# Two-layer modulated trunk mixing sparse attention and retention, with gated projections

A Trainium2 kernel in Tile, and a series of changes to it. Each change is traced through the code, then its result is given.

The input arrives transposed, so each of the 16 tiles `X[k]` holds 128 features of 512 tokens. `start` squares them on ScalarE and sums the squares with `tt` and on TensorE for `rstd`. `mod_add` reduces blocks of `wmod` on VectorE into columns of `MD`, and from these `make_h`, `make_h0` and `make_hh` build each `h` tile as a high and a low part. Weight chunks are loaded by DMA into `wf`, split into `wh` and `wl`, and multiplied by `chunk_mm` with three matmuls per tile and `k` into PSUM tiles of the tags `px` and `pj`, which the evacuation functions read. The `WORK` loop interleaves these matmuls with modulation steps and bias units; the order between engines follows from which tiles each instruction reads and writes and from the slot counts: 28 for `g`, three per `ring` tag, four each for `px` and `pj`.

## The inputs

The reference program's inputs, by name, type and shape:

~~~text
x: float32 [1, 512, 2048]
c: float32 [1, 2048]
positions: int32 [1, 512]
rel_bias: float32 [32, 8]
norm_gain: float32 [2, 2048]
w_mod: float32 [2, 2048, 6144]
b_mod: float32 [2, 6144]
w_in: float32 [2, 2048, 7504]
q_norm_gain: float32 [2, 128]
k_norm_gain: float32 [2, 128]
ret_norm_gain: float32 [2, 1024]
w_out: float32 [2, 2048, 2048]
~~~

## The kernel

This version passes the check below. Parts that the changes do not touch are left out, as marked.

~~~python
import math
from collections import deque
from contextlib import ExitStack
import numpy as np
import concourse.bass as bass
import concourse.tile as tile
from concourse import mybir
from concourse._compat import with_exitstack
F32 = mybir.dt.float32
F32R = mybir.dt.float32r
BF = mybir.dt.bfloat16
I32 = mybir.dt.int32
AF = mybir.ActivationFunctionType
OP = mybir.AluOpType
PSUM = bass.MemoryType.PSUM
DRAM = bass.MemoryType.DRAM
AX = mybir.AxisListType
P = 128
T = 512
NB = T // P
D = 2048
KT = D // P
DEPTH = 2
HA = 8
HB = 8
N_IN = 7504
QA, KA, VA, GA, QI, KI, WI, QB, KB, VB, GB = (
    0, 1024, 1152, 1280, 2304, 3328, 3392, 3408, 4432, 5456, 6480)
EPS = 1e-6
NEG = -1e30
REPL = -3e38
TOPK = 128
TI = T - TOPK
GBUFS = 28
QC = 256
W12, W11, W22, S3, S1, S2, S4 = range(7)
SEVEN = [("P1", W11, "B11"), ("P6", S2, "T2"), ("P7", S3, "T3"), ("P5", S1, "T1"),
         ("P2", W12, "B21"), ("P4", W22, "T4"), ("P3", S4, "B22")]
BUD = 4.0
MWBUFS = 2
MODN = [{"QA": 0.5, "GA": 1.0, "GB": 1.5, "OUT": 1.65}, {"QK": 0.5, "GA": 1.0}]
DEBUG = False
PLAN = [("S", 0, 0), ("E", 0, 0, 2, 0), ("S", 0, 1), ("E", 0, 0, 2, 1), ("E", 1, 0, 2),
        ("E", 2, 0, 2), ("E", 3, 0, 2), ("E", 4, 0, 3), ("E", 5, 0, 3), ("S", 1), ("E", 6, 0, 4), ("E", 7, 0, 4),
        ("E", 0, 2, 6), ("E", 1, 2, 6), ("S", 2), ("E", 2, 2, 8), ("E", 3, 2, 8), ("S", 3),
        ("S", 4), ("E", 6, 4, 12), ("E", 7, 4, 12), ("S", 5), ("E", 4, 3, 12), ("E", 5, 3, 12), ("S", 6), ("S", 7)]
NE = 8
EARLY = [max(it[3] for it in PLAN if it[0] == "E" and it[1] == i) for i in range(NE)]
FREE = (2, 3, 4)
RMOD = 4.0
RBIAS, KBIAS = 6.0, 3
REST = [(0, 2, k) for k in range(16)] + [(1, q, k) for k in range(16) for q in (0, 1)] + [(1, 2, k) for k in range(16)]
HVA = 2
M0AHEAD = 4
MX0 = 2
WA, WS, WL = 24, 4, 8
C_ID, C_C, C_CAUS, C_INV, C_THR, C_BLK, C_ONE, C_END = 0, 128, 144, 272, 273, 274, 278, 406
C_BM, C_NG, C_RG, C_QG, C_KG, C_RB, C_RS, C_TOP, C_ALL = 406, 502, 534, 550, 552, 554, 562, 570, 571
def shape_constants():
    cst = np.zeros((P, C_END), np.float32)
    cst[:, C_ID:C_ID + P] = np.eye(P, dtype=np.float32)
    q = np.arange(P)
    cst[:, C_CAUS:C_CAUS + P] = np.where(q[None, :] <= q[:, None], 0.0, NEG)
    half = 64
    inv = np.power(10000.0, -np.arange(half, dtype=np.float64) / half).astype(np.float32)
    cst[:, C_INV] = np.concatenate([inv, inv])
    thr = [-3e38] + [float(r) for r in range(1, 17)]
    for k in range(1, 16):
        thr.append(float(math.ceil(16.0 * 2.0 ** (3.0 * k / 16.0) - 1e-9)))
    cst[:, C_THR] = -np.tile((np.array(thr, np.float64) - 0.5).astype(np.float32), 4)
    for t in range(4):
        cst[32 * t:32 * t + 32, C_BLK + t] = 1.0
    cst[:, C_ONE:C_ONE + P] = 1.0
    dec = np.zeros((HB, P, T), np.float32)
    f = np.arange(T)[None, :] - np.arange(P)[:, None]
    for h in range(HB):
        lg = math.log1p(-2.0 ** (-5.0 - h))
        dec[h] = np.where(f >= 0, np.exp(lg * np.maximum(f, 0)) * P ** -0.5, 0.0)
    dec = np.concatenate([dec, dec[:, :, :256], np.zeros((HB, P, P), np.float32), dec[:, :, :P]], axis=2)
    return cst, dec
def laid_out(host):
    cst, dec = shape_constants()
    prm = np.zeros((P, C_ALL - C_END), np.float32)
    def put(c0, rows):
        prm[:, c0 - C_END:c0 - C_END + rows.shape[0]] = rows.T
    cst[:, C_C:C_C + KT] = host["c"].reshape(KT, P).T
    put(C_BM, host["b_mod"].reshape(DEPTH * 3 * KT, P))
    put(C_NG, host["norm_gain"].reshape(DEPTH * KT, P))
    put(C_RG, host["ret_norm_gain"].reshape(DEPTH * HB, P))
    put(C_QG, host["q_norm_gain"])
    put(C_KG, host["k_norm_gain"])
    rel = host["rel_bias"]
    put(C_RB, np.tile(rel, (4, 1)).T)
    put(C_RS, np.tile(np.concatenate([np.zeros_like(rel[:1]), rel[:31]]), (4, 1)).T)
    put(C_TOP, np.tile(rel[31], 16)[None])
    seq = [(0, q, k) for k in range(KT) for q in (0, 1)] + REST
    mod = np.stack([host["w_mod"][l][:, q * D + P * k:q * D + P * (k + 1)].T for l, q, k in seq])
    return {"xt": np.ascontiguousarray(host["x"].reshape(T, D).T), "positions": host["positions"].reshape(T),
            "wmod": mod, "w_in": host["w_in"], "w_out": host["w_out"],
            "const": np.concatenate([cst, prm], axis=1), "decay": dec}
class Group:
    def __init__(self, W, cols, kper, kind, nt, act, evac, pool="pj", pre=None, post=None, name="", kr=(0, KT), t0=0):
        self.W, self.cols, self.kper, self.kind, self.nt = W, cols, kper, kind, nt
        self.act, self.evac, self.pool, self.pre, self.post, self.name = act, evac, pool, pre, post, name
        self.N = sum(w for _, w in cols)
        self.k0, self.k1 = kr
        self.t0 = t0
        self.nch = (self.k1 - self.k0) // kper
        self.ps = None
        self.by_ch = {}
@with_exitstack
def hybrid_trunk(ctx, tc, xt, positions, wmod, w_in, w_out, cst_d, dec_d, out):
    nc = tc.nc
    arena = ctx.enter_context(tc.tile_pool(name="arena", bufs=1))
    ring = ctx.enter_context(tc.tile_pool(name="ring", bufs=3))
    gen = ctx.enter_context(tc.tile_pool(name="gen", bufs=GBUFS))
    small = ctx.enter_context(tc.tile_pool(name="small", bufs=1))
    psum = ctx.enter_context(tc.tile_pool(name="psum", bufs=4, space=PSUM))
    dram = ctx.enter_context(tc.tile_pool(name="dram", bufs=1, space=DRAM))
# ... lines 120 to 124 left out
    ts = nc.vector.tensor_scalar
    dma = nc.sync.dma_start
    adma = nc.scalar.dma_start
    def G(name, dt=F32):
        return gen.tile([P, T], dt, name=name, tag="g")
    def gen_mw(name, dt=F32):
        return gen.tile([P, D], dt, name=name, tag="mw", bufs=MWBUFS)
    def MW():
        return gen_mw("mw")
    def PX(name):
        return psum.tile([P, T], F32, name=name, tag="px")
    def A(i, name, dt=F32):
        return arena.tile([P, T], dt, name=name, tag=f"A{i}")
    def sm(name, n, tag=None, bufs=1, dt=F32):
        return small.tile([P, n], dt, name=name, tag=tag or name, bufs=bufs)
    def f(a):
        return a.bitcast(F32)
    def transposed(o, i, idn):
        nc.tensor.transpose(o, i, idn)
    cst = sm("cst", C_ALL)
    posi = gen.tile([P, T], I32, name="posi", tag="g")
# ... lines 146 to 155 left out
    xs_d = [xt.rearrange("(k p) t -> k p t", p=P), dram.tile([KT, P, T], F32, name="xs1")]
    bias_d = dram.tile([NB, P, HA, T], F32, name="bias_d")
# ... lines 158 to 160 left out
    def bm(l, o, n):
        return cst[:, C_BM + 3 * KT * l + o:C_BM + 3 * KT * l + o + n]
    def ng(l, o, n):
        return cst[:, C_NG + KT * l + o:C_NG + KT * l + o + n]
    MD = [sm(f"md{l}", 3 * KT) for l in range(DEPTH)]
    MB = [sm(f"mb{l}", 3 * KT) for l in range(DEPTH)]
    for l in range(DEPTH):
# ... lines 168 to 170 left out
        nc.vector.tensor_copy(MB[l][:, 2 * KT:], bm(l, 2 * KT, KT))
    def mod_col(l, q, k):
        n = 2 * k + q if q < 2 else 2 * KT + k
        return MD[l][:, n:n + 1]
    tasks = deque()
    flags = set()
    def spawn(g):
        tasks.append(g)
# ... lines 179 to 192 left out
    def need(flag):
        n = 0
        while flag not in flags:
            n += 1
            assert n < 10000 and tasks, flag
            fill(1e9)
        if n:
            print("drained for", flag, n)
# ... lines 201 to 204 left out
    def seven_load(t, g, ch):
        w, col = g.W, g.cols[0][0]
        row = 2 * ch * P * D + col
        for o, at, gap in ((0, QC, P * D - QC), (2 * QC, 0, P * D + QC)):
            dma(t[:, o:o + 2 * QC].rearrange("p (b c) -> p b c", c=QC),
                bass.AP(tensor=w.tensor, offset=w.offset + row + at, ap=[[D, P], [gap, 2], [1, QC]]))
    def seven_hi(i):
        if "sum" not in seven:
            seven["sum"] = sm("wsum", D, tag="cb")
        w, s = wf[i], seven["sum"][:, i % 2 * 1024:(i % 2 + 1) * 1024]
        h = ring.tile([P, 1024], F32R, name="wh", tag="wh")
        act(h[:, :3 * QC], w[:, QC:], AF.Copy)
        tt(s[:, :2 * QC].rearrange("p (b c) -> p b c", c=QC), w[:, :QC].unsqueeze(1).to_broadcast([P, 2, QC]),
           w[:, 2 * QC:].rearrange("p (b c) -> p b c", c=QC), op=OP.subtract)
        tt(s[:, 2 * QC:3 * QC], w[:, 2 * QC:3 * QC], s[:, QC:2 * QC], op=OP.subtract)
        tt(s[:, 3 * QC:], w[:, QC:2 * QC], s[:, 2 * QC:3 * QC], op=OP.subtract)
        if i % 3 < 2:
            t = gen_mw("ws", F32R)
# ... lines 223 to 228 left out
    def seven_lo(i):
        h, s, pieces = whl[i]
        lo = ring.tile([P, 1024], F32R, name="wl", tag="wl")
        tt(lo[:, :3 * QC], wf.pop(i)[:, QC:], f(h[:, :3 * QC]), op=OP.subtract)
        for sh, sl, c in pieces:
            tt(sl, s[:, c], f(sh), op=OP.subtract)
        def part(q):
            if q < 3:
                return h[:, q * QC:(q + 1) * QC], lo[:, q * QC:(q + 1) * QC]
            c0 = (q - 3) * QC
            sh, sl, c = next(p for p in pieces if p[2].start <= c0 < p[2].stop)
            o = c0 - c.start
            return sh[:, o:o + QC], sl[:, o:o + QC]
        whl[i] = h, lo, part
    def load_chunk(i):
        g, ch = stream[i]
        t = G("wf") if i in FREE else ring.tile([P, 1024], F32, name="wf", tag="wf")
        if g.kind == "7":
            seven_load(t, g, ch)
            wf[i] = t
            return
        v = t[:, :g.kper * g.N].rearrange("p (k n) -> p k n", n=g.N)
        o = 0
        for c0, w in g.cols:
            src = g.W[(g.k0 + ch * g.kper) * P:(g.k0 + (ch + 1) * g.kper) * P, c0:c0 + w]
            dma(v[:, :, o:o + w], src.rearrange("(k p) n -> p k n", p=P))
            o += w
        wf[i] = t
    def split_hi(i):
        g, ch = stream[i]
# ... lines 259 to 262 left out
        h = G("wh", F32R) if i in FREE else ring.tile([P, 1024], F32R, name="wh", tag="wh")
        act(h[:, :n], wf[i][:, :n], AF.Copy)
        whl[i] = h
    def split_lo(i):
# ... lines 267 to 271 left out
        lo = G("wl", F32R) if i in FREE else ring.tile([P, 1024], F32R, name="wl", tag="wl")
        tt(lo[:, :n], wf.pop(i)[:, :n], f(whl[i][:, :n]), op=OP.subtract)
        whl[i] = (whl[i], lo)
    def ahead(nd, ns, nh=0):
        while st["dma"] < min(nd, len(stream)):
            load_chunk(st["dma"])
            st["dma"] += 1
        while st["hi"] < min(max(ns, nh), len(stream)):
            split_hi(st["hi"])
            st["hi"] += 1
            if st["split"] < ns:
                split_lo(st["split"])
                st["split"] += 1
        while st["split"] < min(ns, len(stream)):
            split_lo(st["split"])
            st["split"] += 1
# ... lines 288 to 310 left out
    def chunk_mm(i, only=None, late=None):
        g, ch = stream[i]
        if g.ps is None:
            g.ps = [psum.tile([P, T], F32, name=f"pj{n}", tag=g.pool) for n in range(g.nt)]
        end = only is None or only == g.kper - 1
        last = end and ch == g.nch - 1
        wh, wl = whl.pop(i) if end else whl[i]
        for n in range(g.nt):
            for kk in range(g.kper) if only is None else (only,):
                k = g.k0 + ch * g.kper + kk
                ah, al = g.act(k)
                s0, s1 = k == g.k0, k == g.k1 - 1
                if g.kind == "t":
                    o = kk * g.N + n * P
                    q, ah, al = g.ps[n][:, :T - g.t0], ah[:, g.t0:], al[:, g.t0:]
                    mm(q, wh[:, o:o + P], ah, start=s0, stop=False)
                    mm(q, wh[:, o:o + P], al, start=False, stop=False)
                    mm(q, wl[:, o:o + P], ah, start=False, stop=s1)
                else:
                    q = g.ps[n][:, :g.N]
                    o = kk * g.N
                    mm(q, ah[:, n * P:(n + 1) * P], wh[:, o:o + g.N], start=s0, stop=False)
                    mm(q, ah[:, n * P:(n + 1) * P], wl[:, o:o + g.N], start=False, stop=False)
                    mm(q, al[:, n * P:(n + 1) * P], wh[:, o:o + g.N], start=False, stop=s1)
            if last:
                if late is None:
                    g.evac(n, g.ps[n])
                else:
                    late.append((g.evac, n, g.ps[n]))
        if last:
            g.ps = None
    def mod_add(l, q, k, w, lo=0, hi=D):
        init = mpart["t"] if lo else 0.0
        a = mod_col(l, q, k)
        if hi < D:
            a = mpart["t"] = sm("mp", 1, bufs=4)
        if "gate" in state:
            nc.gpsimd.tensor_copy(a, state["gate"])
        nc.vector.tensor_tensor_reduce(w[:, lo:hi], w[:, lo:hi], cb[:, lo:hi], scale=ng(l, k, 1) if q == 1 else 1.0,
                                       scalar=init, op0=OP.mult, op1=OP.add, accum_out=a)
    def mod_end(l, a, n):
        tt(MD[l][:, a:a + n], MD[l][:, a:a + n], MB[l][:, a:a + n], op=OP.add)
    mpart = {}
    steps0 = [(b, lo, lo + D // 2) for b in range(4) for lo in (0, D // 2)] + [(b, 0, D) for b in range(4, 2 * KT)]
    m0 = {"load": 0, "add": 0, "mw": 0}
    m0_tile, m0_last = {}, {}
    def mod0_loads(lim=None):
        while m0["load"] < len(steps0):
            n = m0["load"]
            b, lo, hi = steps0[n]
            done = steps0[m0["add"]][0] if m0["add"] < len(steps0) else 2 * KT
            if lim is not None and n >= lim or b >= done + M0AHEAD:
                break
            if lo == 0:
                keys = [("mw", m0["mw"] % MWBUFS)] + [("HP", j) for j in range(b // 4 + 1, KT // 2)]
                free = [k for k in keys if k not in m0_last or m0_last[k] < done - (b < 2 * KT - 4)]
                if not free:
                    break
                k = min(free, key=lambda k: m0_last.get(k, -1))
                if k[0] == "mw":
                    m0["mw"] += 1
                    m0_tile[b] = MW()
                else:
                    m0_tile[b] = arena.tile([P, D], F32, name="mw0", tag=f"HP{k[1]}")
                m0_last[k] = b
            dma(m0_tile[b][:, lo:hi], wmod[b][:, lo:hi])
            m0["load"] += 1
    def mod0_add():
        n = m0["add"]
        mod0_loads(n + 1)
        b, lo, hi = steps0[n]
        mod_add(0, b % 2, b // 2, m0_tile[b], lo, hi)
        end = b % 2 == 1 and hi == D
        if end:
            mod_end(0, b - 1, 2)
        m0["add"] += 1
        mod0_loads()
        return b // 2, end, (hi - lo) / D
    def mod_rest():
        tiles = {}
        def load(j, lo):
            if j < len(REST):
                if lo == 0:
                    tiles[j] = MW()
                dma(tiles[j][:, lo:lo + D // 2], wmod[2 * KT + j][:, lo:lo + D // 2])
        for j in range(MWBUFS - 1):
            for lo in (0, D // 2):
                load(j, lo)
        for j, (l, q, k) in enumerate(REST):
            for lo in (0, D // 2):
                load(j + MWBUFS - 1, lo)
                mod_add(l, q, k, tiles[j], lo, lo + D // 2)
                if lo and k == KT - 1 and q:
                    mod_end(l, *((0, 2 * KT) if q == 1 else (2 * KT, KT)))
                yield
            tiles.pop(j)
    modgen = iter(())
    Hh, Hl = {}, {}
    HP = {}
    def HLT(k, name):
        if k % 2 == 0:
            HP[k // 2] = arena.tile([P, 4 * T], F32R, name=name, tag=f"HP{k // 2}")
        o = 2 * T * (k % 2)
        t = HP[k // 2][:, o:o + 2 * T]
        return t[:, :T], t[:, T:]
    def make_h(l, k, xt, rstd, between=None):
        u = G("u")
        hh, hl = HLT(k, "h")
        for c, r in zip(HALF, rstd) if isinstance(rstd, list) else [(slice(0, T), rstd)]:
            stt(u[:, c], xt[:, c], mod_col(l, 1, k), r, op0=OP.mult, op1=OP.mult)
            act(hh[:, c], u[:, c], AF.Identity, bias=mod_col(l, 0, k))
        if between:
            between()
        for c in HALF if isinstance(rstd, list) else [slice(0, T)]:
            stt(hl[:, c], u[:, c], mod_col(l, 0, k), f(hh[:, c]), op0=OP.add, op1=OP.subtract)
        Hh[k], Hl[k] = hh, hl
    def put_y(k, yt):
        hh, hl = HLT(k, "y")
        act(hh, yt, AF.Copy)
        tt(hl, yt, f(hh), op=OP.subtract)
        Hh[k], Hl[k] = hh, hl
    YT = {}
    def put_seven(p, y0, y1):
        a, b = slice(0, QC), slice(QC, 2 * QC)
        hp = arena.tile([P, 4 * T], F32R, name="y", tag=f"HP{p}")
# ... lines 436 to 444 left out
        def put(keys, src, th, oh, tl, ol):
            n = src.shape[-1]
            hi, lo = th[:, oh:oh + n], tl[:, ol:ol + n]
            act(hi, src, AF.Copy)
            tt(lo, src, f(hi), op=OP.subtract)
            for j, key in enumerate(keys):
                c = slice(j * QC, (j + 1) * QC)
                names[key] = hi[:, c], lo[:, c]
# ... lines 453 to 457 left out
    def hact(k):
        return Hh[k], Hl[k]
    def add_sq(ssq, xt, k):
        if k == 0:
            act(ssq, xt, AF.Square)
        else:
            q = G("sq")
            act(q, xt, AF.Square)
            tt(ssq, ssq, q, op=OP.add)
    wz = sm("wz", P, dt=BF)
    nc.vector.memset(wz, 0.0)
    def warm(n, on=None):
        if n:
            ps = PX("pw")
            if on is not None:
                mm(ps[:, P:P + 1], ones, on, start=True, stop=True)
            for _ in range(n):
                mm(ps[:, :P], wz, wz, start=True, stop=True)
    HALF = (slice(0, T // 2), slice(T // 2, T))
    def rstd_col(pss, n, then=None, tag="px"):
        r = sm("rcol", NB)
        nc.vector.tensor_reduce(r, pss[:, :n].rearrange("p (k j) -> p j k", j=NB), axis=AX.X, op=OP.add)
        act(r, r, AF.Sqrt, bias=eps, scale=1.0 / D)
        if then:
            then()
        nc.vector.reciprocal(r, r)
        state["prb"] = []
        for c in HALF:
            pb = psum.tile([P, T], F32, name="prb", tag=tag)[:, c]
            for j in range(2):
                n = c.start // P + j
                mm(pb[:, j * P:(j + 1) * P], r[:, n:n + 1].to_broadcast([P, P]), ident, start=True, stop=True)
            state["prb"].append(pb)
    def copy_rstd():
        state["rstd"] = G("rstd")
        for c, pb in zip(HALF, state.pop("prb")):
            act(state["rstd"][:, c], pb, AF.Copy)
    X = {}
    state = {}
    def load_x(k):
        X[k] = A(k, "xT")
        dma(X[k], xs_d[0][k])
    def row_sums(ps, q, col):
        for j in range(NB):
            mm(ps[:, col + j:col + j + 1], q[:, j * P:(j + 1) * P], ones[:, :1], start=True, stop=True)
        return col + NB
    def bcast_c(i):
        ps = PX("pc")
        for j in range(4):
            n = 4 * i + j
            mm(ps[:, j * P:(j + 1) * P], cs[:, n:n + 1].to_broadcast([P, P]), ident, start=True, stop=True)
        return ps
    def make_xr(k):
        if "prb" in state:
            for c, pb in zip(HALF, state["prb"]):
                tt(X[k][:, c], X[k][:, c], pb, op=OP.mult)
        else:
            tt(X[k], X[k], state["rstd"], op=OP.mult)
        return X[k]
    def make_h0(k, xr):
        hv = G("hv") if k < HVA else xr
        hh, hl = HLT(k, "h")
        act(hh, xr, AF.Identity, bias=mod_col(0, 0, k), scale=mod_col(0, 1, k))
        if k < HVA:
            ts(hv, xr, mod_col(0, 1, k), mod_col(0, 0, k), op0=OP.mult, op1=OP.add)
        else:
            act(hv, xr, AF.Identity, bias=mod_col(0, 0, k), scale=mod_col(0, 1, k))
        yield
        tt(hl, hv, f(hh), op=OP.subtract)
        Hh[k], Hl[k] = hh, hl
        yield
    def start():
        rot, bias = rot_tables(), bias_tables()
        for k in range(KT):
            load_x(k)
        dma(posi, bass.AP(tensor=positions.tensor, offset=positions.offset, ap=[[0, P], [1, T]]))
        mod0_loads(4)
        ahead(2, 0)
        mod0_loads(8)
        ahead(5, 0)
        warm(WA)
        act(cs, cst[:, C_C:C_C + KT], AF.Silu)
        act(sm("dummy", 1), cs[:, :1], AF.Sqrt, bias=eps, scale=0.0)
        bias_parts()
        pc = [bcast_c(i) for i in range(4)]
        def put_c(i):
            v = cb[:, i * T:(i + 1) * T]
            if i % 2:
                nc.vector.tensor_copy(v, pc[i])
            else:
                act(v, pc[i], AF.Copy)
# ... lines 549 to 551 left out
        def get_ind(u):
            ind[u] = indicators(*UNITS[u])
        def begin(u):
            pend.append(unit_mm(*UNITS[u], ind[u]))
        def flush(n=0):
            while len(pend) > n:
                unit_end(*pend.pop(0))
        pss = psum.tile([P, T], F32, name="prs", tag="pj")
        ssq, col = G("ssq"), 0
        for k in range(KT):
            q = G("sq") if k else ssq
            act(q, X[k], AF.Square)
            if k in (3, 5):
                put_c(k - 3)
            if k % 3 == 0 and 0 < k < KT - 1:
                col = row_sums(pss, q, col)
                warm(WS if k < 12 else WL)
            elif k:
                tt(ssq, ssq, q, op=OP.add)
        col = row_sums(pss, ssq, col)
        act(onesr, ones, AF.Copy)
        mod0_add()
        rstd_col(pss, col, None, "pj")
        mod0_add()
        pos_tables()
        get_ind(0)
        ahead(3, 0, 1)
        mod0_add()
        mod0_add()
        begin(0)
        make_h(0, 0, X[0], state["prb"], lambda: ahead(3, 1))
        copy_rstd()
        ahead(3, 2)
        get_ind(1)
        flush()
        st.update(have=0, t=RMOD, tb=0.0, done=0)
        hgen, xr = {}, {}
        def get_xr(k):
            if k < KT and k not in xr:
                xr[k] = make_xr(k)
        def mod_step():
            if m0["add"] < len(steps0):
                b, lo, hi = steps0[m0["add"]]
                if b % 2 and hi == D:
                    get_xr(b // 2)
                k, end, size = mod0_add()
            else:
                end, size = False, 1
            for j in list(hgen):
                next(hgen.pop(j))
                st["have"] = j + 1
            if end:
                hgen[k] = make_h0(k, xr.pop(k))
                next(hgen[k])
                if k == 1:
                    next(hgen.pop(k))
                    st["have"] = k + 1
            return size
        st["have"] = 1
        ahead(7, 2)
        late, after = [], None
        for i, only, kend, cost in WORK:
            while st["have"] < kend:
                if DEBUG:
                    print("forced", i, st["have"], kend)
                mod_step()
            if kend == 2 and len(ind) == NEU:
                flags.add("early")
                ahead(5, 4)
                for u in range(1, NEU):
                    begin(u)
                    flush(1)
                flush()
                ind.clear()
            end = only is None or only == stream[i][0].kper - 1
            ahead(max(st["done"] + 3, i + 1), max(st["done"] + 1, i + 1))
            chunk_mm(i, only, late)
            st["done"] += end
            ns = st["done"] + 1 if end else 0
            ahead(0, 0, st["done"] + 2 if end else 0)
            st["t"] += cost
            unit = False
            if st["have"] >= KBIAS:
                if "pos" not in flags:
                    flags.add("pos")
                    next(bias)
                    for l in range(DEPTH):
                        ts(gqk[l], cst[:, C_QG + l:C_QG + l + 1], cst[:, C_KG + l:C_KG + l + 1], P ** -0.5,
                           op0=OP.mult, op1=OP.mult)
                st["tb"] += cost
                unit = st["tb"] >= RBIAS
                st["tb"] -= RBIAS * unit
            if unit:
                next(bias)
            ahead(ns + 3, ns)
            while st["t"] >= RMOD:
                st["t"] -= RMOD * mod_step()
            for ev, n, ps in late:
                ev(n, ps)
            late.clear()
            while stores and st["have"] > 1:
                stores.popleft()()
            if unit:
                next(bias)
        X.clear()
        st["i"] = NS
        while stores:
            stores.popleft()()
        spawn(rot)
        spawn(bias)
    def pre_l1(ch):
        for k in (2 * ch + 4, 2 * ch + 5):
            if 6 <= k < KT:
                make_h(1, k, X[k], state["rstd"])
        if ch == 7:
            X.clear()
    hp = {}
    def make_hh(k, hf):
        c = HALF[hf]
        if not hf:
            hp[k] = G("u")
            Hh[k], Hl[k] = HLT(k, "h")
        u = hp[k] if not hf else hp.pop(k)
        stt(u[:, c], X[k][:, c], mod_col(1, 1, k), state["prb"][hf], op0=OP.mult, op1=OP.mult)
        act(Hh[k][:, c], u[:, c], AF.Identity, bias=mod_col(1, 0, k))
        stt(Hl[k][:, c], u[:, c], mod_col(1, 0, k), f(Hh[k][:, c]), op0=OP.add, op1=OP.subtract)
    def s_halves(i):
        g = stream[i][0]
        w = [whl.pop(i + d) for d in range(3)]
        g.ps = [psum.tile([P, T], F32, name=f"pj{n}", tag=g.pool) for n in range(g.nt)]
        for hf in range(2):
            for d in range(3):
                for k in (2 * d, 2 * d + 1):
                    if hf or d:
                        make_hh(k, hf)
                for n in (2 * hf, 2 * hf + 1):
# ... lines 688 to 696 left out
    def rot_tables():
# ... lines 698 to 725 left out
        yield 1.8, False
    def pos_tables():
        pos = G("pos")
        nc.gpsimd.tensor_copy(pos, posi)
        pt = sm("pt", P)
        p4 = pos.rearrange("p (m l) -> p l m", l=4)
        for tl in range(4):
            act(pt[32 * tl:32 * tl + 32, :], p4[32 * tl:32 * tl + 32, tl, :], AF.Identity,
                bias=cst[32 * tl:32 * tl + 32, C_THR:C_THR + 1], scale=1.0)
        tab.update(pos=pos, pt=pt)
# ... lines 736 to 752 left out
    UNITS = [(3, 0), (3, 1)]
    NEU = len(UNITS)
    UNITS += [(j, q) for j in range(NB) for q in range(8) if (j, q) not in UNITS]
    def indicators(j, q, tile_=None):
        w = P * (j + 1)
        ind = []
        for i in range(2):
            t = gen.tile([P, 2 * T], BF, name="ind", tag="g") if tile_ is None else tile_[:, 2 * T * i:2 * T * (i + 1)]
# ... lines 761 to 766 left out
    def unit_mm(j, q, ind):
        w = P * (j + 1)
        ps = PX("pb")
        for i in range(3):
            for tau in (3, 0, 1, 2):
                mm(ps[32 * tau:32 * tau + 32, :w], tab["parts"][i], ind[tau],
                   start=i == 0, stop=i == 2, tile_position=(0, 32 * tau))
        return j, q, ps
    def unit_end(j, q, ps):
        w = P * (j + 1)
        bt = G("bt")
        act(bt[:, :w], ps[:, :w], AF.Identity, bias=tab["top"])
        def store():
            (dma if st["i"] else nc.gpsimd.dma_start)(out=bias_d[j].rearrange("(q r) h s -> q (r h) s", q=8)[q][:, :w], in_=bt[:, :w])
        stores.append(store)
    def bias_tables():
        todo = deque(UNITS[NEU:])
        def take(n):
            units = [todo.popleft() for _ in range(min(n, len(todo)))]
            t = gen.tile([P, 8 * T], BF, name="ind", tag="mw", bufs=MWBUFS) if n > 1 and units else None
            return [(*u, indicators(*u, t and t[:, 4 * T * m:4 * T * (m + 1)])) for m, u in enumerate(units)]
# ... lines 788 to 804 left out
    def layer(l):
        W_in, W_out = w_in[l], w_out[l]
        first = l == 0
        L = {}
# ... lines 809 to 856 left out
        SAB = {}
        def evac_qi(base):
            def ev(n, ps):
                nt = base + n
                sa = A(2 * nt, "sa", F32R)[:, :TI]
                sb = A(2 * nt + 1, "sb", F32R)[:, :TI]
                ps = ps[:, :TI]
                act(sa[0:64], ps[0:64], AF.Copy)
                act(sb[64:128], ps[64:128], AF.Copy)
                tt(sa[64:128], ps[0:64], f(sa[0:64]), op=OP.subtract)
                tt(sb[0:64], ps[64:128], f(sb[64:128]), op=OP.subtract)
                SAB[nt] = (sa, sb)
                spawn(idx_task(nt))
# ... lines 870 to 909 left out
        def evac_vb(half):
            def ev(j, ps):
                m = sm("vm", 4, bufs=2 * NB)
                t = G("vc")
                for n in range(4):
                    act(t[:, n * P:(n + 1) * P], ps[:, n * P:(n + 1) * P], AF.Copy, accum_out=m[:, n:n + 1])
                ts(m, m, -1.0 / P, None, op0=OP.mult)
                vc[half, j] = t, m
            return ev
        def evac_qk(g):
            got = {}
            def ev(n, ps):
                if n == 0 and first:
                    need("rot")
                if n == 0 and g == 0:
                    need(("idx", l))
                b = A(2 * n, "rb_")
                t = A(8 + 2 * g + n, "ra_") if 2 * g + n < 8 else G("ra_")
                act(b[0:64], ps[64:128], AF.Copy)
                act(b[64:128], ps[0:64], AF.Copy)
                tt(t, ps, tab["cos"], op=OP.mult)
                got[n] = (b, t)
                if n == 3:
                    spawn(rot_task(g, got))
# ... lines 934 to 950 left out
        def ret_task(h, q, k):
# ... lines 952 to 965 left out
            S = {}
            def scores(ps, o, j, c0):
                n = T - c0
                kb = slice(j * P, (j + 1) * P)
                dst = ps[:, o:o + n]
                mm(dst, kh[:, kb], qh[:, c0:], start=True, stop=False)
                mm(dst, kh[:, kb], ql[:, c0:], start=False, stop=False)
                mm(dst, kl[:, kb], qh[:, c0:], start=False, stop=True)
            def split(ps, d, width):
                s, sh, sl = G("s"), G("sh", F32R), G("sl", F32R)
                tt(s[:, :width], ps[:, :width], d[:, :width], op=OP.mult)
                act(sh[:, :width], s[:, :width], AF.Copy)
                tt(sl[:, :width], s[:, :width], f(sh[:, :width]), op=OP.subtract)
                return sh, sl
# ... lines 980 to 1023 left out
        Y = {}
        def evac_qa(g):
            got = {}
            def ev(j, ps):
                if j == 0:
                    need(("sc", l, HB - 1))
                    got["ss"] = sm("ssq4", 4 * NB, bufs=2)
                q = got[j] = G("qtok")
                act(q, ps, AF.Copy)
                scr = G("qsq")
                for n in range(4):
                    act(scr[:, :P], ps[:, n * P:(n + 1) * P], AF.Square,
                        accum_out=got["ss"][:, 4 * j + n:4 * j + n + 1])
                if j == NB - 1:
                    spawn(rq_task(g, got))
# ... lines 1039 to 1063 left out
        def att_task(h, qh, ql):
# ... lines 1065 to 1077 left out
            def logits(ps, o, j):
                w = max(P * (j + 1), 256)
                qb = slice(j * P, (j + 1) * P)
                dst = ps[:, o:o + w]
                mm(dst, qh[:, qb], L["KH"][:, :w], start=True, stop=False)
                mm(dst, qh[:, qb], L["KL"][:, :w], start=False, stop=False)
                mm(dst, ql[:, qb], L["KH"][:, :w], start=False, stop=True)
# ... lines 1085 to 1117 left out
            PT = {}
# ... lines 1119 to 1149 left out
        def evac_g(base):
            def ev(n, ps):
                k = base + n
                need(("att", l, k) if k < 8 else ("ret", l, k - 8))
                s = G("silu")
                act(s, ps, AF.Silu)
                tt(Y[k], Y[k], s, op=OP.mult)
            return ev
        def post_seven(ch):
            for p in (ch - 1,) if 0 < ch < 7 else (6, 7) if ch == 7 else ():
                put_seven(p, Y.pop(2 * p), Y.pop(2 * p + 1))
        def seven_chunk(i):
            g, ch = stream[i]
            if g.ps is None:
                g.ps = {}
                for n, (prod, _, _) in enumerate(SEVEN):
                    t = psum.tile([P, T], F32, name="p7", tag="px" if n < 4 else "pj")
                    own = g.end and prod == "P3"
                    u = psum.tile([P, T], F32, name="p7", tag="pj") if own else t
                    g.ps[prod] = t, [t[:, :QC], u[:, :QC] if own else t[:, QC:]], own
            chs = range(ch, min(ch + 2, g.nch)) if g.end and ch == g.nch - 2 else range(ch, ch + 1)
            parts = [whl.pop(i + d)[2] for d in range(len(chs))]
            last = chs[-1] == g.nch - 1
            for prod, q, b in SEVEN:
                for m in range(2):
                    _, dst, own = g.ps[prod]
                    c = slice(m * P, (m + 1) * P)
                    for part, k in zip(parts, chs):
                        (wh, wl), (bh, bl) = part(q), YT[k][b]
                        stop = k == g.nch - 1 and (own or m == 1)
                        mm(dst[m], wh[:, c], bh, start=k == 0 and (own or m == 0), stop=False)
                        mm(dst[m], wh[:, c], bl, start=False, stop=False)
                        mm(dst[m], wl[:, c], bh, start=False, stop=stop)
                    if last and own:
                        seven_fin(g, prod, m)
                if last:
                    if prod in g.fin and not own:
                        for m in range(2):
                            seven_fin(g, prod, m)
                    seven_out(g, prod)
            if last:
                g.ps = None
        res = {}
        def xs_of(d, g, i, t):
            k = 4 * g.idx + 2 * i
            return d[k:k + 2, :, t * QC:(t + 1) * QC].rearrange("k p c -> p k c")
        def halves(v):
            return v.rearrange("p (k c) -> p k c", c=QC)
        outv = out.rearrange("(k p) t -> k p t", p=P)
        def pre_seven(g):
            def pre(ch):
                if ch == g.nch - 3:
                    for i, t in ((0, 0), (0, 1), (1, 0), (1, 1)) if g.end else ((0, 1),):
                        res[i, t] = G("xr")
                        dma(halves(res[i, t]), xs_of(xs_d[l], g, i, t))
            return pre
        def gated(g, i, v):
            for m in range(2):
                c = slice(m * QC, (m + 1) * QC)
                act(v[:, c], v[:, c], AF.Copy, scale=mod_col(l, 2, 4 * g.idx + 2 * i + m))
        def seven_put(g, i, t, v):
            gated(g, i, v)
            if g.end:
                r = res.pop((i, t))
                tt(v, v, r, op=OP.add)
            else:
                nc.gpsimd.dma_start(out=halves(v), in_=xs_of(xs_d[l], g, i, t), accum_op=OP.add)
            (dma if g.end else nc.gpsimd.dma_start)(out=xs_of(outv, g, i, t), in_=halves(v))
        def seven_base(g, prod, i, t, v):
            gated(g, i, v)
            r = res.pop((i, t))
            tt(r, r, v, op=OP.add)
            g.fin[prod] = i, t, r
        def seven_fin(g, prod, m):
            i, t, r = g.fin[prod]
            c = slice(m * QC, (m + 1) * QC)
            k = 4 * g.idx + 2 * i + m
            stt(r[:, c], g.ps[prod][1][m], mod_col(l, 2, k), r[:, c], op0=OP.mult, op1=OP.add)
            dma(outv[k][:, t * QC:(t + 1) * QC], r[:, c])
        def seven_out(g, prod):
            ps, u = g.ps[prod][0], g.u
            if prod == "P1":
                u["1"] = G("u1")
                act(u["1"], ps, AF.Copy)
            elif prod == "P6":
                u["2"] = G("u2")
                tt(u["2"], ps, u["1"], op=OP.add)
                if g.end:
                    seven_base(g, "P2", 0, 0, u.pop("1"))
            elif prod == "P7":
                u["3"] = G("u3")
                tt(u["3"], ps, u["2"], op=OP.add)
            elif prod == "P5":
                tt(u["2"], ps, u["2"], op=OP.add)
                v = G("uc")
                tt(v, ps, u["3"], op=OP.add)
                seven_base(g, "P3", 0, 1, u.pop("2"))
                if g.end:
                    seven_base(g, "P4", 1, 0, u.pop("3"))
                seven_put(g, 1, 1, v)
            elif prod not in g.fin:
                i, v = (0, u.pop("1")) if prod == "P2" else (1, u.pop("3"))
                tt(v, ps, v, op=OP.add)
                seven_put(g, i, 0, v)
        def post_last(ch):
            for k in (2 * ch, 2 * ch + 1) if ch < 6 else (12, 13, 14, 15) if ch == 7 else ():
                put_y(k, Y.pop(k))
        xr = {}
        ss = {}
        def pre_out(g):
            def pre(ch):
                if ch == 0:
                    for n in range(4):
                        t = G("xr")
                        dma(t, xs_d[l][4 * g + n])
                        xr[4 * g + n] = t
            return pre
        def evac_out(g):
            def ev(n, ps):
                k = 4 * g + n
                t = A(k, "xn") if first else G("xo")
                stt(t, ps, mod_col(l, 2, k), xr.pop(k), op0=OP.mult, op1=OP.add)
                if first:
                    X[k] = t
                    if k == 0:
                        ss["t"] = G("ssq")
                    if k < KT - 4:
                        add_sq(ss["t"], t, k)
                    if k == KT - 5:
                        act(sm("dummy", 1), ss["t"][:, :1], AF.Sqrt)
                    if k < KT - 4:
                        dma(xs_d[1][k], t)
                else:
                    dma(out[k * P:(k + 1) * P, :], t)
            return ev
        def out_halves(i):
# ... lines 1286 to 1289 left out
            for hf, c in enumerate(HALF):
                q = [G("sq") for _ in range(2)]
                for n in range(4):
                    k = KT - 4 + n
                    ps = psum.tile([P, T], F32, name="po", tag=("px", "pj")[hf])[:, :nh]
# ... lines 1295 to 1325 left out
        S = Group(W_in, [(KA, 256), (KI, 80)], 2, "tok", 4, hact, evac_s, pre=None if first else pre_l1, name="S")
        part = {}
        def keep(key, w):
            def ev(n, ps):
                t = G("part")[:, :w]
                act(t, ps[:, :w], AF.Copy)
                part[key, n] = t
            return ev
        def joined(keys, evac, w, base=0):
            def ev(n, ps):
                t = G("join")[:, :w]
                tt(t, ps[:, :w], part.pop(keys[n]), op=OP.add)
                evac(base + n, t)
            return ev
        if first:
            def more(key, w):
                def ev(n, ps):
                    t = part[key, n]
                    tt(t, ps[:, :w], t, op=OP.add)
                return ev
# ... lines 1346 to 1411 left out
    WORK = []
# ... lines 1413 to 1424 left out
_INS = ["x", "c", "positions", "rel_bias", "norm_gain", "w_mod", "b_mod", "w_in",
        "q_norm_gain", "k_norm_gain", "ret_norm_gain", "w_out"]
def kernel(**inputs):
# ... lines 1428 to 1431 left out
    for name, a in laid_out({n: np.ascontiguousarray(inputs[n]) for n in _INS}).items():
        arrays[f"in_{name}_dram"] = a
        args.append(nc.dram_tensor(f"in_{name}_dram", a.shape, mybir.dt.from_np(a.dtype),
                                   kind="ExternalInput").ap())
    args.append(nc.dram_tensor("out_0_dram", (D, T), F32, kind="ExternalOutput").ap())
# ... lines 1437 to 1441 left out
~~~

## The check

Each version is built for the chip and then run in the instruction-level simulator with its race detector on. The run must end, and the outputs must be finite and agree with the reference within bounds. A version can fail by a data race (a PSUM bank conflict among them), a semaphore race, a deadlock, NaN or inf, wrong values, a read of memory that it has not written, or a refusal by the build. The simulator fills memory that was never written with NaN and refuses most reads of bytes that still belong to an earlier tile. Tile gives a tile its slot at its first write; tiles of one tag take their slots in the order in which the code first writes them, while other ready work may be reordered; a deadlock over slots is found when the kernel is built.

## Change 1, to the kernel above

~~~diff
--- before.py
+++ after.py
@@ -53,7 +53,7 @@
 HVA = 2
 M0AHEAD = 4
 MX0 = 2
-WA, WS, WL = 24, 4, 8
+WA, WS, WL, WK = 24, 4, 8, 36
 C_ID, C_C, C_CAUS, C_INV, C_THR, C_BLK, C_ONE, C_END = 0, 128, 144, 272, 273, 274, 278, 406
 C_BM, C_NG, C_RG, C_QG, C_KG, C_RB, C_RS, C_TOP, C_ALL = 406, 502, 534, 550, 552, 554, 562, 570, 571
 def shape_constants():
@@ -623,6 +623,7 @@
                     flush(1)
                 flush()
                 ind.clear()
+                warm(WK)
             end = only is None or only == stream[i][0].kper - 1
             ahead(max(st["done"] + 3, i + 1), max(st["done"] + 1, i + 1))
             chunk_mm(i, only, late)
~~~

A call warm(WK), with WK set to 36, adds a run of dummy matmuls after the early bias units are flushed and ind is cleared. Two things are to be checked: whether the px slot that warm takes has had its earlier readers issued by then, and whether its matmuls leave the PSUM banks of every open accumulation group untouched.

`warm` takes one tile with `PX("pw")`, out of four `px` slots. Just before it in the same branch, `begin(1)` has taken a `px` tile for `PX("pb")`, and `flush()` has called `unit_end`, whose `act(bt[:, :w], ps[:, :w], AF.Identity, bias=tab["top"])` is that tile's last read. The read waits for unit 1's own matmuls, which stand ahead of the 36 new ones. Its `bt` needs a `g` slot, and of the 28 only four, `wh` and `wl` of chunks 2 and 3, have been written by `ahead(5, 4)` to await later matmuls. A `px` slot comes free without any TensorE work behind `warm`.

A `px` or `pj` tile is `[P, T]` F32, 512 × 4 = 2 KiB per partition: one bank each, eight in all. The added matmuls have `start=True`; the Trainium skill's page "PSUM — Partial Sum Buffer" states that this clears bits only in the bank holding the output. An open group keeps its own tiles, so its bits and sums stay. `wz` was memset to 0.0, and no instruction in `warm` reads `ps`.

Verdict: it passes the check.

Result: the version passed the check.

## Change 2, to the kernel above

~~~diff
--- before.py
+++ after.py
@@ -51,6 +51,7 @@
 RBIAS, KBIAS = 6.0, 3
 REST = [(0, 2, k) for k in range(16)] + [(1, q, k) for k in range(16) for q in (0, 1)] + [(1, 2, k) for k in range(16)]
 HVA = 2
+PEMOD = 2
 M0AHEAD = 4
 MX0 = 2
 WA, WS, WL = 24, 4, 8
@@ -94,7 +95,12 @@
     put(C_RS, np.tile(np.concatenate([np.zeros_like(rel[:1]), rel[:31]]), (4, 1)).T)
     put(C_TOP, np.tile(rel[31], 16)[None])
     seq = [(0, q, k) for k in range(KT) for q in (0, 1)] + REST
-    mod = np.stack([host["w_mod"][l][:, q * D + P * k:q * D + P * (k + 1)].T for l, q, k in seq])
+    def block(l, q, k):
+        w = host["w_mod"][l][:, q * D + P * k:q * D + P * (k + 1)]
+        if (l, q) == (0, 0) and k < PEMOD:
+            return w.reshape(KT, P, P).transpose(1, 0, 2).reshape(P, D)
+        return w.T
+    mod = np.stack([block(*s) for s in seq])
     return {"xt": np.ascontiguousarray(host["x"].reshape(T, D).T), "positions": host["positions"].reshape(T),
             "wmod": mod, "w_in": host["w_in"], "w_out": host["w_out"],
             "const": np.concatenate([cst, prm], axis=1), "decay": dec}
@@ -242,7 +248,7 @@
         whl[i] = h, lo, part
     def load_chunk(i):
         g, ch = stream[i]
-        t = G("wf") if i in FREE else ring.tile([P, 1024], F32, name="wf", tag="wf")
+        t = ring.tile([P, 1024], F32, name="wf", tag="wf")
         if g.kind == "7":
             seven_load(t, g, ch)
             wf[i] = t
@@ -351,9 +357,19 @@
     def mod_end(l, a, n):
         tt(MD[l][:, a:a + n], MD[l][:, a:a + n], MB[l][:, a:a + n], op=OP.add)
     mpart = {}
-    steps0 = [(b, lo, lo + D // 2) for b in range(4) for lo in (0, D // 2)] + [(b, 0, D) for b in range(4, 2 * KT)]
+    steps0 = [(b, lo, lo + D // 2) for b in (1, 3) for lo in (0, D // 2)] + [(b, 0, D) for b in range(4, 2 * KT)]
     m0 = {"load": 0, "add": 0, "mw": 0}
-    m0_tile, m0_last = {}, {}
+    m0_tile, m0_last = {}, {("HP", KT // 2 - 1 - k): 2 * k for k in range(PEMOD)}
+    pe_tile = {}
+    def pe_loads(k):
+        pe_tile[k] = arena.tile([P, D], F32, name="mwp", tag=f"HP{KT // 2 - 1 - k}")
+        for lo in (0, D // 2):
+            dma(pe_tile[k][:, lo:lo + D // 2], wmod[2 * k][:, lo:lo + D // 2])
+    def pe_mod(k):
+        w, ps = pe_tile.pop(k), PX("pm")
+        for n in range(KT):
+            mm(ps[:, :1], w[:, n * P:(n + 1) * P], cs[:, n:n + 1], start=n == 0, stop=n == KT - 1)
+        act(mod_col(0, 0, k), ps[:, :1], AF.Identity, bias=MB[0][:, 2 * k:2 * k + 1])
     def mod0_loads(lim=None):
         while m0["load"] < len(steps0):
             n = m0["load"]
@@ -382,7 +398,7 @@
         mod_add(0, b % 2, b // 2, m0_tile[b], lo, hi)
         end = b % 2 == 1 and hi == D
         if end:
-            mod_end(0, b - 1, 2)
+            mod_end(0, *((b, 1) if b < 2 * PEMOD else (b - 1, 2)))
         m0["add"] += 1
         mod0_loads()
         return b // 2, end, (hi - lo) / D
@@ -531,10 +547,12 @@
         for k in range(KT):
             load_x(k)
         dma(posi, bass.AP(tensor=positions.tensor, offset=positions.offset, ap=[[0, P], [1, T]]))
+        mod0_loads(2)
+        pe_loads(0)
+        ahead(2, 0)
         mod0_loads(4)
-        ahead(2, 0)
-        mod0_loads(8)
-        ahead(5, 0)
+        pe_loads(1)
+        ahead(3, 0)
         warm(WA)
         act(cs, cst[:, C_C:C_C + KT], AF.Silu)
         act(sm("dummy", 1), cs[:, :1], AF.Sqrt, bias=eps, scale=0.0)
@@ -563,21 +581,22 @@
             act(q, X[k], AF.Square)
             if k in (3, 5):
                 put_c(k - 3)
-            if k % 3 == 0 and 0 < k < KT - 1:
+            if k % 3 == 0 and 0 < k < KT - 1 or k >= KT - 2:
+                if k == KT - 2:
+                    col = row_sums(pss, ssq, col)
                 col = row_sums(pss, q, col)
-                warm(WS if k < 12 else WL)
+                if k < KT - 2:
+                    warm(WS if k < 12 else WL)
             elif k:
                 tt(ssq, ssq, q, op=OP.add)
-        col = row_sums(pss, ssq, col)
+        rstd_col(pss, col, None, "pj")
         act(onesr, ones, AF.Copy)
+        pos_tables()
         mod0_add()
-        rstd_col(pss, col, None, "pj")
         mod0_add()
-        pos_tables()
         get_ind(0)
         ahead(3, 0, 1)
-        mod0_add()
-        mod0_add()
+        pe_mod(0)
         begin(0)
         make_h(0, 0, X[0], state["prb"], lambda: ahead(3, 1))
         copy_rstd()
@@ -608,9 +627,11 @@
                     st["have"] = k + 1
             return size
         st["have"] = 1
-        ahead(7, 2)
+        ahead(5, 2)
         late, after = [], None
         for i, only, kend, cost in WORK:
+            if kend == 2 and pe_tile:
+                pe_mod(1)
             while st["have"] < kend:
                 if DEBUG:
                     print("forced", i, st["have"], kend)
@@ -644,7 +665,7 @@
             if unit:
                 next(bias)
             ahead(ns + 3, ns)
-            while st["t"] >= RMOD:
+            while st["t"] >= RMOD and not (pe_tile and m0["add"] == 3):
                 st["t"] -= RMOD * mod_step()
             for ev, n, ps in late:
                 ev(n, ps)
~~~

The first two layer-0 shift columns are computed by matmuls in pe_mod instead of mod_add, all wf chunks go to the ring, and the start-up loads, row sums and mod steps are reordered. Two things are to be checked: whether the ring's three wf slots cover every load issued ahead of its split, and whether pe_mod(1) writes mod_col(0, 0, 1) before make_h0 reads it.

Loads are issued by `ahead(2, 0)`, `ahead(3, 0)` and `ahead(5, 2)`. Before the last, `ahead(3, 0, 1)`, `ahead(3, 1)` and `ahead(3, 2)` split chunks 0 and 1, and `split_lo` makes the final read of a `wf` tile. Five loads less two splits leaves chunks 2, 3 and 4 in three slots. In the loop, `ahead(ns + 3, ns)` can issue one load ahead of the split that frees its slot. That split follows in the same call and reads a chunk already loaded, so the split does not wait on that load, and no cycle forms.

`make_h0` for `k = 1` is created by the step with `b` = 3 and `hi == D`, index 3 of `steps0`; `start` runs indices 0 and 1. The condition `not (pe_tile and m0["add"] == 3)` holds index 3 back while tile 1 is in `pe_tile`. `have` is 1, so forced steps begin at `kend == 2`, and `pe_mod(1)` stands in front of them. Its `act` writes column 2 with `MB[0][:, 2:3]` added, and `mod_end(0, 3, 1)` touches column 3 alone. `make_h0` reads after the write.

Verdict: it passes the check.

Result: the version passed the check.

## Change 3, on top of change 2

~~~diff
--- before.py
+++ after.py
@@ -398,7 +398,7 @@
         mod_add(0, b % 2, b // 2, m0_tile[b], lo, hi)
         end = b % 2 == 1 and hi == D
         if end:
-            mod_end(0, *((b, 1) if b < 2 * PEMOD else (b - 1, 2)))
+            mod_end(0, b - 1, 2)
         m0["add"] += 1
         mod0_loads()
         return b // 2, end, (hi - lo) / D
~~~

In mod0_add, mod_end again adds the bias to both columns of every pair, including the pairs whose shift column pe_mod computes. Two things are to be checked: whether column 0 of MD[0] has been written when mod_end(0, 0, 2) reads it, and whether the shift column of k = 1 receives its MB[0] bias exactly once before make_h0 reads it.

`steps0` begins with two halves of `b` = 1 and two of `b` = 3, so `mod_add` writes columns 1 and 3 of `MD[0]`; columns 0 and 2 are written by `pe_mod`. In `start`, two calls of `mod0_add` stand ahead of `pe_mod(0)`. The second takes `(1, 1024, 2048)`: its reduction ends in column 1, and as `hi == D`, `end` is true. `mod_end(0, 0, 2)` then reads `MD[0][:, 0:2]`. Column 1 is written; the write of column 0 is `act(mod_col(0, 0, k), ...)` in `pe_mod(0)`, later in the code, so it is ordered behind this read instead of before it. The run stops at this half-written operand. On column 0 alone a chip would lose nothing, since `pe_mod(0)` overwrites it.

For `k = 1` the loop's condition keeps index 3 behind `pe_mod(1)`, which already adds `MB[0][:, 2:3]` as its `bias`. `mod_end(0, 2, 2)` then adds the same column again, so that shift carries its bias twice. This second fault lies in the `WORK` loop, behind the read of column 0, so the run stops before it.

Verdict: it reads memory that it has not written, or goes out of bounds.

Result: the version read memory that it had not written, or went out of bounds.

~~~text
RuntimeError: Attempt to read data for sbuf tensor md0_89 (id: 15) accessed memory that's partially uninitialized
~~~

## Change 4, to the kernel above

~~~diff
--- before.py
+++ after.py
@@ -617,7 +617,7 @@
                 mod_step()
             if kend == 2 and len(ind) == NEU:
                 flags.add("early")
-                ahead(5, 4)
+                ahead(5, 4, 6)
                 for u in range(1, NEU):
                     begin(u)
                     flush(1)
~~~

The ahead call in the early branch now lets split_hi run through chunk 5, while the limits for loads and for split_lo stay at 5 and 4. Two things are to be checked: whether wf[5] has been loaded by the time split_hi(5) reads it, and whether the ring's three wh slots serve chunks 0, 1 and 5 without a write that waits on a later matmul.

Ahead of the `WORK` loop, `ahead(7, 2)` brings `st["dma"]` to 7, so the loads of chunks 0 to 6 stand in the code before the branch, and the limit 5 adds none. `wf[5]` is a ring tile: chunks 2, 3 and 4 are in `FREE`, so chunks 0, 1 and 5 take the three `wf` slots, and chunk 6 takes the one that `split_lo(0)` released in `ahead(3, 1)`. `split_hi(5)` reads a tile whose DMA is already issued, and that tile stays until `split_lo(5)`.

With `st["hi"]` at 2 and `max(ns, nh)` at 6, the loop runs `split_hi` on 2, 3, 4 and 5; `split_lo` follows for 2 and 3 and stops because 4 is not below `ns`. Chunks 2, 3 and 4 write `G("wh")`. Chunk 5 is the third ring `wh`, after 0 and 1, so it waits for no matmul. The fourth, chunk 6, comes when `st["done"] + 2` reaches 7, with chunk 0 finished. In `g`, the `wh` of chunk 4 makes five `wh` and `wl` tiles held for later matmuls, against 28 slots.

Verdict: it passes the check.

Result: the version passed the check.
